# A change to a kernel

A Trainium2 kernel in Tile for eight cores. Each change is traced through the code before it is run; then its result is given, and at the end why.

## The inputs

From the reference program:

~~~python
D_MODEL = 2048
BATCH = 1
SEQ = 256
DEPTH = 2
CHUNK = 64
N_MIXERS = 2
N_ATTN_LAYERS = (DEPTH + 1) // 2
N_GLA_LAYERS = DEPTH // 2
DIFF_HEAD_DIM = 128
DIFF_HEADS = D_MODEL // (2 * DIFF_HEAD_DIM)
Q_BLOCK = 128
GLA_HEADS = 4
GLA_KEY_DIM = D_MODEL // 2
GLA_VAL_DIM = D_MODEL
GLA_DK = GLA_KEY_DIM // GLA_HEADS
GLA_DV = GLA_VAL_DIM // GLA_HEADS
GLA_GATE_RANK = 16
GLA_GATE_TAU = 16.0
D_FF = 4 * D_MODEL
DN_ALPHA = (2.0 * DEPTH) ** 0.25
DN_BETA = (8.0 * DEPTH) ** -0.25
LN_EPS = 1e-5
RMS_EPS = 1e-6
kernel_name = "hybrid_diffattn_gla_deepnorm_encoder"
_drawn_inputs = setup_float32
def setup_float32(seed: int = 0) -> dict:
    key = jax.random.key(0)
    ks = jax.random.split(key, 20)
    D = D_MODEL
    NA, NG = N_ATTN_LAYERS, N_GLA_LAYERS
    def nrm(k, shape, scale):
        return jax.random.normal(k, shape, jnp.float32) * scale
    x = nrm(ks[0], (BATCH, SEQ, D), 1.0)
    qk_cols = 4 * DIFF_HEADS * DIFF_HEAD_DIM
    v_cols = 2 * DIFF_HEADS * DIFF_HEAD_DIM
    attn_w_qkv = jnp.concatenate(
        [nrm(ks[1], (NA, D, qk_cols), D ** -0.5),
         nrm(ks[2], (NA, D, v_cols), D ** -0.5 * DN_BETA)], axis=-1)
    attn_w_o = nrm(ks[3], (NA, v_cols, D), v_cols ** -0.5 * DN_BETA)
    attn_lambda = nrm(ks[4], (NA, 4, DIFF_HEAD_DIM), 0.1)
    attn_subln = 1.0 + nrm(ks[5], (NA, 2 * DIFF_HEAD_DIM), 0.01)
    gla_w_in = jnp.concatenate(
        [nrm(ks[6], (NG, D, 2 * GLA_KEY_DIM), D ** -0.5),
         nrm(ks[7], (NG, D, GLA_VAL_DIM), D ** -0.5 * DN_BETA),
         nrm(ks[8], (NG, D, GLA_VAL_DIM), D ** -0.5),
         nrm(ks[9], (NG, D, GLA_GATE_RANK), D ** -0.5)], axis=-1)
    gla_w_gk2 = nrm(ks[10], (NG, GLA_GATE_RANK, GLA_KEY_DIM), GLA_GATE_RANK ** -0.5)
    gla_b_gk = nrm(ks[11], (NG, GLA_KEY_DIM), 0.01)
    gla_norm = 1.0 + nrm(ks[12], (NG, GLA_DV), 0.01)
    gla_w_o = nrm(ks[13], (NG, GLA_VAL_DIM, D), GLA_VAL_DIM ** -0.5 * DN_BETA)
    mlp_w1 = nrm(ks[14], (DEPTH, D, D_FF), D ** -0.5 * DN_BETA)
    mlp_w2 = nrm(ks[15], (DEPTH, D_FF, D), D_FF ** -0.5 * DN_BETA)
    ln_g = 1.0 + nrm(ks[16], (DEPTH, 2, D), 0.01)
    ln_b = nrm(ks[17], (DEPTH, 2, D), 0.01)
    return {"x": x,
            "attn_w_qkv": attn_w_qkv, "attn_w_o": attn_w_o,
            "attn_lambda": attn_lambda, "attn_subln": attn_subln,
            "gla_w_in": gla_w_in, "gla_w_gk2": gla_w_gk2, "gla_b_gk": gla_b_gk,
            "gla_norm": gla_norm, "gla_w_o": gla_w_o,
            "mlp_w1": mlp_w1, "mlp_w2": mlp_w2,
            "ln_g": ln_g, "ln_b": ln_b}
def setup_float32(seed=0):
    import zlib
    import numpy as np
    out = dict(_drawn_inputs(seed))
    spreads = {}
    factors = {'attn_subln': 8.0, 'gla_b_gk': 8.0, 'gla_norm': 8.0, 'ln_g': 2.692, 'ln_b': 2.732}
    for name, (base, spread) in spreads.items():
        noise = np.random.default_rng([zlib.crc32(name.encode()), seed]).standard_normal(out[name].shape)
        drawn = base * np.exp(spread * noise) if base else spread * noise
        out[name] = __import__('jax').numpy.asarray(drawn.astype(out[name].dtype))
    for name, factor in factors.items():
        out[name] = (out[name] * factor).astype(out[name].dtype)
    return out
def setup_inputs():
    return {k: jnp.asarray(v).astype(jnp.bfloat16) for k, v in setup_float32(0).items()}
~~~

## The kernel

This version passes the check below.

~~~python
import itertools
import math
import concourse.bass as bass
from concourse import mybir
from concourse.masks import make_identity
BF = mybir.dt.bfloat16
F32 = mybir.dt.float32
ALU = mybir.AluOpType
ACTF = mybir.ActivationFunctionType
AX = mybir.AxisListType
GROUPS = [list(range(8))]
ALPHA = (2.0 * 2) ** 0.25
LAM_INIT = 0.8 - 0.6 * math.exp(-0.3 * 0)
LN_EPS = 1e-5
RMS_EPS = 1e-6
D = 2048
KO = 16
def input_shard_spec():
    a = ("core_a", "core_b", "hbm")
    return {
        "attn_w_o": (None, a, None),
        "gla_w_o": (None, a, None),
        "mlp_w1": (None, None, a),
        "mlp_w2": (None, a, None),
        "gla_w_gk2": (None, None, a),
        "gla_b_gk": (None, a),
        "gla_norm": (None, "hbm"),
    }
class Kernel:
    def __init__(self, tc, ins, outs, per, work, work2, mm, sm):
        self.tc, self.nc, self.ins, self.out = tc, tc.nc, ins, outs[0]
        self.per, self.work, self.work2, self.mm, self.sm = per, work, work2, mm, sm
        self.evac_flip = 0
        self.wq_inflight, self.depth, self.hold, self.sent = [], 6, None, None
    def pt(self, shape, dt, name):
        return self.per.tile(shape, dt, name=name, tag=name)
    def load_weights(self):
        nc, ins = self.nc, self.ins
        sp = nc.sync
        x = ins["x"]
        self.x_nat = [self.per.tile([128, D], BF, name=f"xnat{h}", tag=("gk", "gq")[h]) for h in range(2)]
        for c in range(2):
            self.wdma(self.x_nat[0][:, c * 1024:(c + 1) * 1024], x[0, 0:128, c * 1024:(c + 1) * 1024])
        pid = sp.partition_id()
        wqkv = ins["attn_w_qkv"][0].rearrange("(ko p) c -> p ko c", p=128)
        win = ins["gla_w_in"][0].rearrange("(ko p) c -> p ko c", p=128)
        def ld(name, src, shape):
            t = self.pt(shape, BF, name)
            i = 0
            steps = (4, 4, 4, 4) if shape[2] == 128 else (2, 1, 2, 1, 2) if shape[1] == 8 else \
                (4, 4, 4, 4) if self.depth > 4 else (3, 3, 3, 3, 4)
            for step in steps:
                self.wdma(t[:, i:i + step, :], src[:, i:i + step, :])
                i += step
            return t
        self.wq = ld("wq", wqkv[:, :, bass.ds(pid * 256, 256)], [128, KO, 256])
        self.wk = ld("wk", wqkv[:, :, bass.ds(2048 + pid * 256, 256)], [128, KO, 256])
        self.wv = ld("wv", wqkv[:, :, bass.ds(4096 + pid * 256, 256)], [128, KO, 256])
        self.ld, self.pid, self.win = ld, pid, win
        self.wo, self.w1, self.w2 = [None] * 2, [None] * 2, [None] * 2
        self.load_wo(0)
        self.depth = 4
        self.wdma(self.x_nat[1][:, :1024], x[0, 128:256, :1024])
        self.wdma(self.x_nat[1][:, 1024:], x[0, 128:256, 1024:])
        self.load_w1(0)
        self.load_w2(0)
    def wdma(self, out, in_):
        d = self.nc.sync.dma_start(out=out, in_=in_)
        n = self.depth
        if len(self.wq_inflight) >= n:
            self.tc.add_manual_dep(d.ins, self.wq_inflight[-n].ins.name,
                                   mybir.DependencyInfo(mybir.DependencyClass.Sync, mybir.DependencyReason.DATA),
                                   reason="weight stream depth")
        self.wq_inflight.append(d)
        if self.hold is not None:
            self.tc.add_manual_dep(d.ins, self.hold.ins.name,
                                   mybir.DependencyInfo(mybir.DependencyClass.Sync, mybir.DependencyReason.DATA),
                                   reason="exchange before the weight stream")
            self.hold = None
    def load_wo(self, l):
        src = self.ins["attn_w_o" if l == 0 else "gla_w_o"][0].rearrange("(k p) c -> p k c", p=128)
        t = self.pt([128, 4, 2, 512], BF, ("wo0", "wk")[l])
        for n in range(4):
            self.wdma(t[:, n], src[:, :, n * 512:(n + 1) * 512])
        self.wo[l] = t
    def load_w1(self, l, js=range(4)):
        w1 = self.ins["mlp_w1"][l].rearrange("(ko p) c -> p ko c", p=128)
        self.w1[l] = self.w1[l] or [None] * 4
        for j in js:
            self.w1[l][j] = self.ld(f"w1_{j}", w1[:, :, j * 256:(j + 1) * 256], [128, KO, 256])
    def load_w2(self, l, js=range(4)):
        w2 = self.ins["mlp_w2"][l].rearrange("(k p) c -> p k c", p=128)
        self.w2[l] = self.w2[l] or [None] * 4
        for j in js:
            self.w2[l][j] = self.ld(f"w2_{j}", w2[:, :, j * 512:(j + 1) * 512], [128, 8, 512])
    def load_gla(self):
        ld, pid, win = self.ld, self.pid, self.win
        self.gz = self.pt([128, KO, 16], BF, "gz")
        self.wdma(self.gz[:], win[:, :, 6144:6160])
        self.gk = ld("gk", win[:, :, bass.ds(1024 + pid * 128, 128)], [128, KO, 128])
        self.gq = ld("gq", win[:, :, bass.ds(pid * 128, 128)], [128, KO, 128])
        self.gr = ld("gr", win[:, :, bass.ds(4096 + pid * 256, 256)], [128, KO, 256])
        self.gv = ld("gv", win[:, :, bass.ds(2048 + pid * 256, 256)], [128, KO, 256])
        self.load_wo(1)
    def setup(self):
        nc, ins, pt, work = self.nc, self.ins, self.pt, self.work
        nc.scalar.preload_act_table_set("natural_log_exp_and_others")
        self.pair = nc.vector.partition_id() // 2
        vec = self.vec = pt([8, 128], BF, "vec")
        nc.vector.memset(vec[:], 0.0)
        ident = pt([128, 128], BF, "ident")
        make_identity(nc, ident[:])
        self.ident = ident
        q = nc.gpsimd
        lam = self.lam = pt([1, 4, 128], BF, "lam")
        q.dma_start(out=lam[:], in_=ins["attn_lambda"][0:1])
        q.dma_start(out=vec[0:2, :], in_=ins["attn_subln"][0].rearrange("(a p) -> a p", p=128))
        q.dma_start(out=vec[2:4, :], in_=ins["gla_norm"][0].rearrange("(a p) -> a p", p=128))
        q.dma_start(out=vec[4:5, :], in_=ins["gla_b_gk"][0:1])
        lnrow = self.lnrow = work.tile([8, 2, 4, 256], BF, name="lnrow", tag="recv1")
        for i, src in enumerate((ins["ln_g"], ins["ln_b"])):
            q.dma_start(out=lnrow[:, i], in_=src.rearrange("l c (s f) -> s (l c) f", f=256))
        self.causal = pt([128, 128], F32, "causal")
        nc.vector.memset(self.causal[:], 1.0)
        q.affine_select(out=self.causal[:], in_=self.causal[:], pattern=[[1, 128]], compare_op=ALU.is_ge,
                        fill=0.0, base=0, channel_multiplier=-1)
        pidg = q.partition_id()
        x = ins["x"]
        self.res = [None, None]
        for h in range(2):
            r = self.work2.tile([128, 256], BF, name=f"res{h}", tag=f"res{h}")
            for s in range(8):
                q.dma_start(out=r[s * 16:(s + 1) * 16, :],
                            in_=x[0, bass.ds(h * 128 + pidg * 16, 16), s * 256:(s + 1) * 256])
            self.res[h] = r
        self.wgk2 = pt([16, 128], BF, "wgk2")
        q.dma_start(out=self.wgk2[:], in_=ins["gla_w_gk2"][0])
        self.ones_row = pt([1, 128], F32, "ones_row")
        nc.vector.memset(self.ones_row[:], 1.0)
        self.mrow = pt([1, 128], BF, "mrow")
        nc.vector.memset(self.mrow[:, 0:64], 1.0)
        nc.vector.memset(self.mrow[:, 64:128], 0.0)
        self.mcol = pt([1, 256], BF, "mcol")
        nc.vector.memset(self.mcol[:, 0:192], 0.0)
        nc.vector.memset(self.mcol[:, 192:256], -1e30)
        self.ones_b = pt([128, 1], BF, "ones_b")
        nc.vector.memset(self.ones_b[:], 1.0)
        self.ln_eps = pt([128, 1], F32, "ln_eps")
        nc.vector.memset(self.ln_eps[:], LN_EPS)
        self.rms_eps = pt([128, 1], F32, "rms_eps")
        nc.vector.memset(self.rms_eps[:], RMS_EPS)
        self.delta = pt([128, 16], BF, "delta")
        dl32 = self.dl32 = pt([128, 16], F32, "dl32")
        nc.vector.tensor_reduce(out=dl32[:], in_=ident[:].rearrange("p (s t) -> p t s", t=16), axis=AX.X, op=ALU.add)
        nc.vector.tensor_copy(self.delta[:], dl32[:])
        self.sel = pt([128, 240], BF, "sel")
        nc.vector.memset(self.sel[:], 0.0)
        nc.vector.tensor_copy(self.sel[:, 112:128], self.delta[:])
        self.mstat = pt([128, 128], F32, "mstat")
        nc.vector.tensor_scalar(self.mstat[:].rearrange("p (s t) -> p s t", t=16),
                                dl32[:].unsqueeze(1).broadcast_to((128, 8, 16)), 1.0 / D, None, op0=ALU.mult)
        self.expand = pt([8, 8, 16], BF, "expand")
        nc.vector.tensor_copy(self.expand[:], ident[:8, :8].unsqueeze(2).broadcast_to((8, 8, 16)))
    def setup_lam(self):
        nc, pt, lam = self.nc, self.pt, self.lam
        pr = pt([1, 2, 128], F32, "lampr")
        nc.vector.tensor_tensor(pr[:], lam[:, 0::2, :], lam[:, 1::2, :], op=ALU.mult)
        ls = pt([1, 2], F32, "lams")
        nc.vector.tensor_reduce(out=ls[:], in_=pr[:], axis=AX.X, op=ALU.add)
        le = pt([1, 2], F32, "lame")
        nc.scalar.activation(le[:], ls[:], ACTF.Exp)
        self.lamd = pt([1, 1], F32, "lamd")
        nc.vector.scalar_tensor_tensor(self.lamd[:], le[:, 1:2], -LAM_INIT, le[:, 0:1], op0=ALU.add, op1=ALU.subtract)
    def setup2(self):
        nc, pt, sm = self.nc, self.pt, self.sm
        ps = sm.tile([128, 8], BF, name="ps_vec", tag="sm")
        nc.tensor.transpose(ps[:], self.vec[:], self.ident[:8, :8])
        self.cols = pt([128, 8], F32, "cols")
        nc.vector.tensor_copy(self.cols[:], ps[:])
        self.sub = pt([128, 2], F32, "sub")
        nc.vector.tensor_scalar(self.sub[:], self.cols[:, 0:2], 1.0 - LAM_INIT, None, op0=ALU.mult)
        psl = sm.tile([128, 1], F32, name="ps_lam", tag="sm")
        nc.tensor.matmul(psl[:], self.ones_row[:], self.lamd[:], start=True, stop=True)
        self.neglam = pt([128, 1], F32, "neglam")
        nc.vector.tensor_copy(self.neglam[:], psl[:])
    def setup4(self):
        nc, pt, dl32 = self.nc, self.pt, self.dl32
        self.gsel, self.yT = [], []
        for h in range(2):
            g = pt([128, 240], BF, f"gsel{h}")
            nc.gpsimd.memset(g[:], 0.0)
            self.gsel.append(g)
            y = pt([128, 272], BF, f"yT{h}")
            nc.gpsimd.memset(y[:, 256:272], 0.0)
            self.yT.append(y)
        self.pairm = pt([128, 128], F32, "pairm")
        nc.gpsimd.tensor_scalar(self.pairm[:].rearrange("p (s t) -> p s t", t=16),
                                dl32[:].unsqueeze(1).broadcast_to((128, 8, 16)), 1.0, None, op0=ALU.mult)
        pv = self.pairm[:].rearrange("p (a b) -> p a b", b=32)
        nc.gpsimd.affine_select(out=pv, in_=pv, pattern=[[-32, 4], [0, 32]], compare_op=ALU.is_ge, fill=0.0,
                                base=0, channel_multiplier=1)
        nc.gpsimd.affine_select(out=pv, in_=pv, pattern=[[32, 4], [0, 32]], compare_op=ALU.is_ge, fill=0.0,
                                base=31, channel_multiplier=-1)
    def setup3(self):
        nc, pt, sm, expand, lnrow = self.nc, self.pt, self.sm, self.expand, self.lnrow
        lnv = pt([128, 2, 4, 256], BF, "lnv")
        for i in range(2):
            for c in range(2):
                ps = sm.tile([128, 2, 256], F32, name="ps_lnv", tag="sm")
                nc.tensor.matmul(ps[:], expand[:].rearrange("p s t -> p (s t)"), lnrow[:, i, 2 * c:2 * c + 2, :],
                                 start=True, stop=True)
                self.evac(lnv[:, i, 2 * c:2 * c + 2, :], ps[:])
        self.lng = {(i // 2, i % 2): lnv[:, 0, i, :] for i in range(4)}
        self.lnb = {(i // 2, i % 2): lnv[:, 1, i, :] for i in range(4)}
    def rsqrt(self, out, in_, eps, scale=1.0):
        ln = self.work2.tile([128, 1], F32, name="rsln", tag="rsln")
        self.nc.scalar.activation(ln[:], in_, ACTF.Ln, scale=scale, bias=eps)
        self.nc.scalar.activation(out, ln[:], ACTF.Exp, scale=-0.5)
    def evac(self, out, in_, scale=None):
        self.evac_flip ^= 1
        if self.evac_flip:
            if scale is None:
                self.nc.scalar.copy(out, in_)
            else:
                self.nc.scalar.activation(out, in_, ACTF.Copy, scale=scale)
        else:
            if scale is None:
                self.nc.vector.tensor_copy(out, in_)
            else:
                self.nc.vector.tensor_scalar(out, in_, scale, None, op0=ALU.mult)
    def make_xT(self, h):
        nc = self.nc
        if h == 0:
            self.xT = [None, None]
            self.kT = self.pt([128, 2, 256], BF, "kT")
            self.v = self.pt([128, 2, 256], BF, "v")
        xT = self.per.tile([128, KO, 128], BF, name=f"xT{h}", tag=("gv", "gr")[h])
        self.xT[h] = xT
        for g in range(4):
            ps = self.sm.tile([128, 4, 128], BF, name="ps_x", tag="sm")
            for i in range(4):
                ko = g * 4 + i
                nc.tensor.transpose(ps[:, i, :], self.x_nat[h][:, ko * 128:(ko + 1) * 128], self.ident[:])
            self.evac(xT[:, g * 4:(g + 1) * 4, :], ps[:])
    def attn(self, h):
        nc, wk = self.nc, self.work2
        qT = self.pt([128, 2, 128], BF, f"qT{h}")
        for wt, dst in ((self.wq, qT), (self.wk, self.kT[:, :, h * 128:(h + 1) * 128])):
            ps = [self.mm.tile([128, 128], F32, name="ps_k" if wt is self.wk else "ps_q", tag="mm") for _ in range(2)]
            for ko in range(KO):
                for j in range(2):
                    nc.tensor.matmul(ps[j][:], wt[:, ko, j * 128:(j + 1) * 128], self.xT[h][:, ko, :],
                                     start=ko == 0, stop=ko == KO - 1)
                if ko == 7 or h and wt is self.wk and ko in (3, 11):
                    yield
            for j in range(2):
                (nc.vector.tensor_copy if j else nc.scalar.copy)(dst[:, j, :], ps[j][:])
            yield
        nk = 128 * (h + 1)
        sc = 128.0 ** -0.5
        psv = self.mm.tile([128, 256], F32, name="ps_v", tag="mm")
        def vmm(k0):
            for ko in range(k0, k0 + 8):
                nc.tensor.matmul(psv[:], self.xT[h][:, ko, :], self.wv[:, ko, :], start=ko == 0, stop=ko == KO - 1)
        if h:
            vmm(0)
        ps = self.sm.tile([128, 2, nk], F32, name="ps_s", tag="sm")
        for j in (1, 0):
            nc.tensor.matmul(ps[:, j, :], self.mrow[:], self.mcol[:, 256 - nk:], start=True, stop=False)
            nc.tensor.matmul(ps[:, j, :], qT[:, j, :], self.kT[:, j, :nk], start=False, stop=True)
        mx = wk.tile([128, 2], F32, name="mx", tag="mx")
        nmx = wk.tile([128, 2], F32, name="nmx", tag="nmx")
        p = self.work.tile([128, 2, 256], F32, name="p", tag="p")
        sums = wk.tile([128, 2], F32, name="sums", tag="sums")
        nc.vector.tensor_reduce(out=mx[:], in_=ps[:], axis=AX.X, op=ALU.max)
        nc.vector.tensor_scalar(nmx[:], mx[:], -sc, None, op0=ALU.mult)
        for j in (1, 0):
            nc.scalar.activation(p[:, j, :nk], ps[:, j, :], ACTF.Exp, bias=nmx[:, j:j + 1], scale=sc,
                                 accum_out=sums[:, j:j + 1])
        rs = wk.tile([128, 2], F32, name="rs", tag="rs")
        t1 = self.work.tile([128, 256], F32, name="t1", tag="gx")
        nc.vector.reciprocal(rs[:, 1:2], sums[:, 1:2])
        nc.vector.tensor_scalar(t1[:, :nk], p[:, 1, :nk], rs[:, 1:2], self.neglam[:], op0=ALU.mult, op1=ALU.mult)
        nc.vector.reciprocal(rs[:, 0:1], sums[:, 0:1])
        w = wk.tile([128, 256], BF, name="w", tag="w")
        nc.vector.scalar_tensor_tensor(w[:, :nk], p[:, 0, :nk], rs[:, 0:1], t1[:, :nk], op0=ALU.mult, op1=ALU.add)
        yield
        if not h:
            vmm(0)
        vmm(8)
        nc.scalar.copy(self.v[:, h, :], psv[:])
        yield
        psw = self.sm.tile([128, 2, 128], BF, name="ps_w", tag="sm")
        for b in range(h + 1):
            nc.tensor.transpose(psw[:, b, :], w[:, b * 128:(b + 1) * 128], self.ident[:])
        wT = wk.tile([128, 2, 128], BF, name="wT", tag="wT")
        nc.vector.tensor_copy(wT[:, :h + 1, :], psw[:, :h + 1, :])
        yield
        oT = wk.tile([128, 2, 128], BF, name="oT", tag="oT")
        sq = wk.tile([128, 2, 128], BF, name="sq", tag="sq")
        pso = [self.sm.tile([128, 128], F32, name="ps_o", tag="sm") for _ in range(2)]
        for e in range(2):
            for b in range(h + 1):
                nc.tensor.matmul(pso[e][:], self.v[:, b, e * 128:(e + 1) * 128], wT[:, b, :],
                                 start=b == 0, stop=b == h)
        for e, act in ((0, 0), (1, 1), (1, 0), (0, 1)):
            if act:
                nc.scalar.activation(sq[:, e, :], pso[e][:], ACTF.Square, scale=1.0 / 16.0)
            else:
                nc.vector.tensor_scalar(oT[:, e, :], pso[e][:], self.sub[:, e:e + 1], None, op0=ALU.mult)
        yield
        def stats():
            pss = self.sm.tile([128, 1], F32, name="ps_ss", tag="sm")
            for e in range(2):
                nc.tensor.matmul(pss[:], sq[:, e, :], self.ones_b[:], start=e == 0, stop=e == 1)
            return pss
        yield from self.wo_mm(0, h, oT, stats, 0)
        yield
    def part_tile(self):
        return self.work2.tile([128, D], BF, name="part", tag="part")
    def wo_mm(self, l, h, oT, stats, at):
        nc = self.nc
        part, recv = self.part_tile(), self.recv_tile(h)
        self.evac_flip = 0
        cuts = [0, D] if h else [0, 1024, D]
        pairs = [(recv[:, a:b].bitcast(F32), part[:, a:b].bitcast(F32)) for a, b in zip(cuts, cuts[1:])]
        rstd = None
        if l:
            self.rss[h] = self.work2.tile([128, 1], F32, name="rss", tag="rss")
            ss = self.work2.tile([128, 1], F32, name="ss", tag="ss")
            pairs.insert(0, (self.rss[h][:], ss[:]))
        def mms():
            nonlocal rstd
            for i, (n, c0, c) in enumerate(((0, 0, 512), (1, 0, 512), (2, 0, 512), (3, 0, 256), (3, 256, 256))):
                ps = self.mm.tile([128, c], F32, name="ps_wo", tag="mm")
                for e in range(2):
                    nc.tensor.matmul(ps[:], oT[:, e, :], self.wo[l][:, n, e, c0:c0 + c], start=e == 0, stop=e == 1)
                if i == at:
                    pss = stats()
                    if l:
                        nc.vector.tensor_copy(ss[:], pss[:])
                    else:
                        rstd = self.work2.tile([128, 1], F32, name="rstd_a", tag="rstd_a")
                        self.rsqrt(rstd[:], pss[:], self.rms_eps[:])
                self.evac(part[:, n * 512 + c0:n * 512 + c0 + c], ps[:], None if rstd is None else rstd[:])
                if i == 1:
                    yield
        def block():
            return self.tc.collective(replica_groups=GROUPS, shared_outs=[d for d, _ in pairs], sems=len(pairs), stream=h)
        if h:
            yield from mms()
            with block() as cc:
                for w in [self.send_rows(cc, i, d, s) for i, (d, s) in enumerate(pairs)]:
                    w()
        else:
            with block() as cc:
                m = mms()
                next(m)
                waits = [self.send_rows(cc, i, d, s) for i, (d, s) in enumerate(pairs[:-1])]
                yield
                for _ in m:
                    pass
                waits.append(self.send_rows(cc, len(pairs) - 1, *pairs[-1]))
                for w in waits:
                    w()
        self.recv[h] = recv
    def send_rows(self, cc, i, dst, src):
        inc = cc.remote_dma_broadcast_einops(dst, src, remote_sem=cc.sems[i], rearrange="R (S t) c -> S (R t) c")
        self.sent = cc.last_trigger
        return lambda: cc.wait_inc(cc.sems[i], inc, acquire=[dst])
    def recv_tile(self, h):
        return self.work.tile([128, D], BF, name=f"recv{h}", tag=f"recv{h}")
    def a2a(self, h, part, c0=0, c1=D, recv=None):
        recv = recv or self.recv_tile(h)
        dst = recv[:, c0:c1].bitcast(F32)
        with self.tc.collective(replica_groups=GROUPS, shared_outs=[dst], sems=1, stream=h) as cc:
            self.send_rows(cc, 0, dst, part[:, c0:c1].bitcast(F32))()
        return recv
    def reduce(self, h, part):
        tc = self.tc
        dst, src = self.work.tile([128, 256], BF, name=f"rs{h}", tag=f"rs{h}"), part[:, :D]
        with tc.collective(replica_groups=GROUPS, shared_outs=[dst[:]], shared_ins=[src], sems=1, stream=h) as cc:
            (r,) = cc.sems
            inc = cc.remote_dma_broadcast_einops(dst[:], src, remote_sem=r, reduce="R (S t) (s f) -> S (s t) f",
                                                 sizes={"s": 8}, op=ALU.add)
            cc.wait_inc(r, inc, acquire=[dst[:]], acquire_for_writing=[src])
        return dst
    def gla_rstd(self, h):
        nc, wk = self.nc, self.work
        ps = self.sm.tile([128, 1], F32, name="ps_pr", tag="sm")
        nc.tensor.matmul(ps[:], self.pairm[:], self.rss[h][:], start=True, stop=True)
        rstd = self.work2.tile([128, 1], F32, name="rstd_g", tag="rstd_g")
        self.rsqrt(rstd[:], ps[:], self.rms_eps[:])
        nc.vector.tensor_scalar(self.gsel[h][:, 112:128], self.delta[:], rstd[:], None, op0=ALU.mult)
        return self.gsel[h]
    def ln(self, h, l, s, recv, pair=False, last=False, summed=False):
        nc, wk = self.nc, self.work2
        sel = self.sel
        if pair:
            sel = self.gla_rstd(h)
            yield
        if summed:
            ps = recv
        else:
            ps = self.sm.tile([128, 256], F32, name="ps_y", tag="sm")
            for sg in range(8):
                nc.tensor.matmul(ps[:], sel[:, (7 - sg) * 16:(7 - sg) * 16 + 128], recv[:, sg * 256:(sg + 1) * 256],
                                 start=sg == 0, stop=sg == 7)
        pm = self.sm.tile([128, 2], F32, name="ps_m", tag="sm")
        t = wk.tile([128, 256], F32, name="ln_t", tag="ln_t")
        st = wk.tile([128, 2], F32, name="ln_st", tag="ln_st")
        nc.vector.scalar_tensor_tensor(t[:], self.res[h][:], ALPHA, ps[:], op0=ALU.mult, op1=ALU.add,
                                       accum_out=st[:, 0:1])
        sq = self.work.tile([128, 256], F32, name="ln_sq", tag="ln_sq")
        nc.scalar.activation(sq[:], t[:], ACTF.Square, accum_out=st[:, 1:2])
        yield
        nc.tensor.matmul(pm[:], self.mstat[:], st[:], start=True, stop=True)
        ms = wk.tile([128, 2], F32, name="ln_ms", tag="ln_ms")
        nc.vector.tensor_copy(ms[:], pm[:])
        nv = wk.tile([128, 1], F32, name="ln_nv", tag="ln_nv")
        nc.vector.scalar_tensor_tensor(nv[:], ms[:, 0:1], ms[:, 0:1], ms[:, 1:2], op0=ALU.mult, op1=ALU.subtract)
        rstd = wk.tile([128, 1], F32, name="ln_rstd", tag="ln_rstd")
        self.rsqrt(rstd[:], nv[:], self.ln_eps[:], scale=-1.0)
        u = wk.tile([128, 256], F32, name="ln_u", tag="ln_u")
        nc.vector.scalar_tensor_tensor(u[:], t[:], ms[:, 0:1], self.lng[l, s], op0=ALU.subtract, op1=ALU.mult)
        y = wk.tile([128, 256], BF, name="ln_y", tag="ln_y")
        nc.vector.scalar_tensor_tensor(y[:], u[:], rstd[:], self.lnb[l, s], op0=ALU.mult, op1=ALU.add)
        if last:
            self.gather_out(h, y)
            yield
            return
        yield
        pt = self.sm.tile([128, 2, 128], BF, name="ps_t", tag="sm")
        for j in range(2):
            nc.tensor.transpose(pt[:, j, :], y[:, j * 128:(j + 1) * 128], self.ident[:])
        yT = self.yT[h]
        nc.vector.tensor_copy(yT[:, :256], pt[:].rearrange("p a b -> p (a b)"))
        width = 256
        if (l, s) == (0, 1):
            width = 272
            yield
            pz = self.sm.tile([16, 16], F32, name="ps_z", tag="sm")
            for ko in range(KO):
                b = (ko % 2) * 128 + (ko // 2) * 16
                nc.tensor.matmul(pz[:], self.gz[:, ko, :], yT[:, b:b + 16], start=ko == 0, stop=ko == KO - 1)
            nc.vector.tensor_copy(yT[:16, 256:272], pz[:])
        self.g[h] = self.gather(h, yT, width)
        yield
        res = wk.tile([128, 256], F32, name=f"res{h}", tag=f"res{h}")
        nc.vector.scalar_tensor_tensor(res[:], u[:], rstd[:], self.lnb[l, s], op0=ALU.mult, op1=ALU.add)
        self.res[h] = res
        yield
    def gather(self, h, src, width):
        tc = self.tc
        g = self.work.tile([128, 8, 272], BF, name=f"g{h}", tag=f"g{h}")
        dst = g[:, :, :width]
        with tc.collective(replica_groups=GROUPS, shared_outs=[dst], sems=1, stream=h) as cc:
            (r,) = cc.sems
            inc = cc.remote_dma_broadcast_einops(dst, src[:, :width], remote_sem=r, repeat="R p f -> S p R f")
            self.sent = cc.last_trigger
            cc.wait_inc(r, inc, acquire=[dst])
        return g
    def gather_out(self, h, y):
        tc = self.tc
        o = self.work.tile([128, D], BF, name=f"out{h}", tag=f"recv{h}")
        dst = [o[:, i * 1024:(i + 1) * 1024] for i in range(2)]
        with tc.collective(replica_groups=GROUPS, shared_outs=dst, sems=2, stream=h) as cc:
            inc = [cc.remote_dma_broadcast_einops(dst[i].rearrange("p (s f) -> p s f", f=256),
                                                  y[i * 64:(i + 1) * 64, :], remote_sem=cc.sems[i], sizes={"s": 4},
                                                  repeat="R (s t) f -> S (R t) s f") for i in range(2)]
            for i in range(2):
                cc.wait_inc(cc.sems[i], inc[i], acquire=[dst[i]])
        for i, q in enumerate((self.nc.sync, self.nc.scalar if h else self.nc.sync)):
            q.dma_start(out=self.out[0, h * 128:(h + 1) * 128, i * 1024:(i + 1) * 1024], in_=dst[i])
    @staticmethod
    def hview(g, ko):
        sg, j = ko // 2, ko % 2
        return g[:, :, j * 128 + sg * 16:j * 128 + sg * 16 + 16]
    def mlp1(self, h, l, g, f1T):
        nc, wk = self.nc, self.work
        for q in range(4):
            ps = self.mm.tile([128, 2, 8, 16], F32, name="ps_f1", tag="mm")
            for b in range(2):
                w = self.w1[l][q]
                for ko in range(KO):
                    nc.tensor.matmul(ps[:, b], w[:, ko, b * 128:b * 128 + 128], self.hview(g, ko),
                                     start=ko == 0, stop=ko == KO - 1)
                if b == 0:
                    yield
            r = self.work2.tile([128, 256], BF, name="relu", tag="relu")
            nc.scalar.activation(r[:], ps[:].rearrange("p a b c -> p (a b c)"), ACTF.Relu)
            nc.vector.tensor_tensor(f1T[:, q * 2:(q + 1) * 2, :].rearrange("p a b -> p (a b)"), r[:], r[:], op=ALU.mult)
            yield
    def mlp2(self, h, l, f1T, part, split):
        nc = self.nc
        self.evac_flip = 0
        def block(n, c0, c):
            ps = self.mm.tile([128, c], F32, name="ps_f2", tag="mm")
            for b in range(8):
                nc.tensor.matmul(ps[:], f1T[:, b, :], self.w2[l][n][:, b, c0:c0 + c], start=b == 0, stop=b == 7)
                if b == 3 and n < 3:
                    yield
            self.evac(part[:, n * 512 + c0:n * 512 + c0 + c], ps[:])
        for n in range(3):
            yield from block(n, 0, 512)
            if n < 2:
                yield
        if not split:
            yield
            yield from block(3, 0, 256)
            yield
            yield from block(3, 256, 256)
            self.recv[h] = self.reduce(h, part)
            yield
            return
        recv = self.recv_tile(h)
        pairs = [(recv[:, a:b].bitcast(F32), part[:, a:b].bitcast(F32)) for a, b in ((0, 1536), (1536, D))]
        with self.tc.collective(replica_groups=GROUPS, shared_outs=[d for d, _ in pairs], sems=2, stream=h) as cc:
            waits = [self.send_rows(cc, 0, *pairs[0])]
            yield
            yield from block(3, 0, 256)
            yield
            yield from block(3, 256, 256)
            waits.append(self.send_rows(cc, 1, *pairs[1]))
            for w in waits:
                w()
        self.recv[h] = recv
        yield
    def mlp(self, h, l, g):
        part = self.part_tile()
        f1T = self.work2.tile([128, 8, 128], BF, name="f1T", tag="f1T")
        yield from self.mlp1(h, l, g, f1T)
        if l == 0 and h == 1:
            self.load_w1(1, [0, 1, 2])
        yield from self.mlp2(h, l, f1T, part, h == 1)
    def proj(self, ps, w, c0, g, half):
        for ko in range(half * 8, half * 8 + 8):
            self.nc.tensor.matmul(ps, w[:, ko, c0:c0 + 128], self.hview(g, ko), start=ko == 0, stop=ko == KO - 1)
    def keep_warm(self, n):
        ps = self.sm.tile([128, 128], F32, name="ps_warm", tag="sm")
        for _ in range(n):
            self.nc.tensor.matmul(ps[:], self.ident[:], self.ident[:], start=True, stop=True)
    def gla(self, h, g):
        nc, wk, sm, mm = self.nc, self.work, self.sm, self.mm
        fl = "p a b c -> p (a b c)"
        f2 = "p a b -> p (a b)"
        act, dve, pe = nc.scalar, nc.vector, nc.tensor
        psg = sm.tile([128, 8, 16], F32, name="ps_g", tag="sm")
        pe.matmul(psg[:], self.wgk2[:], g[:16, :, 256:272], start=True, stop=True)
        psk = mm.tile([128, 8, 16], F32, name="ps_gk", tag="mm")
        self.proj(psk[:], self.gk, 0, g, 0)
        gb = self.cols[:, 4:5]
        a = wk.tile([128, 128], F32, name="ga", tag="ga")
        mn = wk.tile([128, 128], F32, name="gx", tag="gx")
        act.activation(a[:], psg[:].rearrange(f2), ACTF.Abs, bias=gb)
        act.activation(a[:], a[:], ACTF.Exp, scale=-1.0)
        act.activation(a[:], a[:], ACTF.Ln, bias=1.0)
        dve.tensor_scalar(mn[:], psg[:].rearrange(f2), gb, 0.0, op0=ALU.add, op1=ALU.min)
        yield
        self.proj(psk[:], self.gk, 0, g, 1)
        bs = wk.tile([128, 128], F32, name="gbs", tag="gbs")
        dve.tensor_tensor_scan(bs[:], mn[:], a[:], 0.0, op0=ALU.add, op1=ALU.subtract)
        bias = wk.tile([128, 3], F32, name="gbias", tag="gbias")
        dve.tensor_scalar(bias[:, 1:2], bs[:, 63:64], 1.0 / 16, None, op0=ALU.mult)
        dve.tensor_scalar(bias[:, 0:1], bs[:, 63:64], -1.0 / 16, None, op0=ALU.mult)
        if h == 0:
            dve.tensor_scalar(bias[:, 2:3], bs[:, 127:128], 1.0 / 16, None, op0=ALU.mult)
        yield
        psq = mm.tile([128, 8, 16], F32, name="ps_gq", tag="mm")
        self.proj(psq[:], self.gq, 0, g, 0)
        eq = wk.tile([128, 128], F32, name="geq", tag="geq")
        ek = wk.tile([128, 128], F32, name="gek", tag="gek")
        es = wk.tile([128, 128], F32, name="ges", tag="ges")
        act.activation(ek[:], bs[:], ACTF.Exp, bias=bias[:, 1:2], scale=-1.0 / 16)
        act.activation(eq[:], bs[:], ACTF.Exp, bias=bias[:, 0:1], scale=1.0 / 16)
        if h == 0:
            act.activation(es[:], bs[:], ACTF.Exp, bias=bias[:, 2:3], scale=-1.0 / 16)
        else:
            act.activation(es[:], bs[:], ACTF.Exp, scale=1.0 / 16)
        yield
        self.proj(psq[:], self.gq, 0, g, 1)
        kinv = wk.tile([128, 128], BF, name="kinv", tag="kinv")
        qd = wk.tile([128, 128], BF, name="qd", tag="qd")
        dve.tensor_tensor(kinv[:], psk[:].rearrange(f2), ek[:], op=ALU.mult)
        dve.scalar_tensor_tensor(qd[:], psq[:].rearrange(f2), 1.0 / 16, eq[:], op0=ALU.mult, op1=ALU.mult)
        if h == 0:
            self.kst = self.pt([128, 128], BF, "kst")
            dve.tensor_tensor(self.kst[:], psk[:].rearrange(f2), es[:], op=ALU.mult)
        else:
            qi = wk.tile([128, 128], BF, name="qi", tag="qi")
            dve.scalar_tensor_tensor(qi[:], psq[:].rearrange(f2), 1.0 / 16, es[:], op0=ALU.mult, op1=ALU.mult)
        yield
        psr = [mm.tile([128, 8, 16], F32, name="ps_gr", tag="mm") for _ in range(2)]
        sg = wk.tile([128, 2, 128], F32, name="gsg", tag="gsg")
        sr = wk.tile([128, 2, 128], F32, name="gsr", tag="gsr")
        def silu(e, stage):
            r, t = psr[e][:].rearrange(f2), sg[:, e, :]
            if stage == 0:
                act.activation(t, r, ACTF.Abs)
                act.activation(t, t, ACTF.Exp, scale=-1.0)
                act.activation(t, t, ACTF.Ln, bias=1.0)
            elif stage == 1:
                dve.scalar_tensor_tensor(t, r, 0.0, t, op0=ALU.min, op1=ALU.subtract)
                act.activation(t, t, ACTF.Exp)
            else:
                dve.scalar_tensor_tensor(sr[:, e, :], r, self.cols[:, 2 + e:3 + e], t, op0=ALU.mult, op1=ALU.mult)
        width = 128 * (h + 1)
        ap = wk.tile([128, 256], BF, name="gap", tag="gap")
        ar = wk.tile([128, 8, 256], BF, name="gar", tag="gar")
        def scores():
            psa = sm.tile([128, width], F32, name="ps_at", tag="sm")
            pe.matmul(psa[:, :128], kinv[:], qd[:], start=True, stop=True)
            if h:
                pe.matmul(psa[:, 128:], self.kst[:], qi[:], start=True, stop=True)
            dve.tensor_tensor(ap[:, :128], psa[:, :128], self.causal[:], op=ALU.mult)
            if h:
                dve.tensor_copy(ap[:, 128:], psa[:, 128:])
            dst = ar[:, :, :width]
            with self.tc.collective(replica_groups=GROUPS, shared_outs=[dst], sems=1, stream=h) as cc:
                inc = cc.remote_dma_broadcast_einops(dst, ap[:, :width], remote_sem=cc.sems[0], repeat="R p f -> S p R f")
                cc.wait_inc(cc.sems[0], inc, acquire=[dst])
        self.proj(psr[0][:], self.gr, 0, g, 0)
        yield
        self.proj(psr[0][:], self.gr, 0, g, 1)
        if h == 0:
            scores()
        silu(0, 0)
        yield
        self.proj(psr[1][:], self.gr, 128, g, 0)
        if h == 0:
            silu(0, 1)
        yield
        self.proj(psr[1][:], self.gr, 128, g, 1)
        yield
        psv = [mm.tile([128, 8, 16], F32, name="ps_gv", tag="mm") for _ in range(2)]
        self.proj(psv[0][:], self.gv, 0, g, 0)
        if h:
            scores()
            silu(0, 1)
        else:
            silu(0, 2)
            silu(1, 0)
        yield
        self.proj(psv[0][:], self.gv, 0, g, 1)
        vT = wk.tile([128, 2, 128], BF, name="gvT", tag="gvT")
        act.copy(vT[:, 0, :], psv[0][:].rearrange(f2))
        if h:
            silu(0, 2)
            silu(1, 0)
        yield
        self.proj(psv[1][:], self.gv, 128, g, 0)
        if h:
            silu(1, 1)
        yield
        self.proj(psv[1][:], self.gv, 128, g, 1)
        act.copy(vT[:, 1, :], psv[1][:].rearrange(f2))
        yield
        v = self.gvn[h] = self.pt([128, 256], BF, f"gvn{h}")
        for e in range(2):
            psvt = sm.tile([128, 128], BF, name="ps_vt", tag="sm")
            pe.transpose(psvt[:], vT[:, e, :], self.ident[:])
            (act.copy if e else dve.tensor_copy)(v[:, e * 128:(e + 1) * 128], psvt[:])
        if h == 0:
            silu(1, 1)
            self.keep_warm(8)
        silu(1, 2)
        at = wk.tile([128, 256], BF, name="gat", tag="gat")
        slot = [ar[:, bass.ds(self.pair * 2 + i, 1), :width].rearrange("p a f -> p (a f)") for i in range(2)]
        dve.tensor_tensor(at[:, :width], slot[0], slot[1], op=ALU.add)
        yield
        og = self.work2.tile([128, 2, 128], BF, name="oT", tag="oT")
        sq = self.work2.tile([128, 2, 128], BF, name="sq", tag="sq")
        pso = [sm.tile([128, 128], F32, name="ps_go", tag="sm") for e in range(2)]
        def out(e):
            if h:
                pe.matmul(pso[e][:], self.gvn[0][:, e * 128:(e + 1) * 128], at[:, 128:], start=True, stop=False)
            pe.matmul(pso[e][:], v[:, e * 128:(e + 1) * 128], at[:, :128], start=h == 0, stop=True)
            dve.tensor_tensor(og[:, e, :], pso[e][:], sr[:, e, :], op=ALU.mult)
        out(0)
        yield
        out(1)
        if h == 0:
            self.keep_warm(6)
        for e in range(2):
            act.activation(sq[:, e, :], pso[e][:], ACTF.Square, scale=512.0 ** -0.5)
        yield
        def stats():
            pss = sm.tile([128, 1], F32, name="ps_ss", tag="sm")
            for e in range(2):
                pe.matmul(pss[:], sq[:, e, :], self.ones_b[:], start=e == 0, stop=e == 1)
            return pss
        yield from self.wo_mm(1, h, og, stats, 1)
        if h == 0:
            self.hold = self.sent
            self.load_w1(1, [3])
        yield
def weave(main, *sides):
    n = 0
    pending = sorted(((at, k) for k, (_, ats) in enumerate(sides) for at in ats))
    for _ in main:
        n += 1
        while pending and pending[0][0] <= n:
            next(sides[pending.pop(0)[1]][0], None)
    for gen, _ in sides:
        for _ in gen:
            pass
def kernel(tc, ins, outs):
    E = mybir.EngineType
    with tc.sbuf_pool(name="per", bufs=1) as per, tc.sbuf_pool(name="work", bufs=1) as work, \
            tc.sbuf_pool(name="work2", bufs=2) as work2, \
            tc.psum_pool(name="mm", bufs=4) as mm, tc.psum_pool(name="sm", bufs=4) as sm, \
            tc.manual_schedule(engines={E.PE, E.Activation, E.DVE, E.SP}):
        K = Kernel(tc, ins, outs, per, work, work2, mm, sm)
        K.g, K.recv, K.rss, K.gvn = [None, None], [None, None], [None, None], [None, None]
        recv = K.recv
        K.load_weights()
        K.setup()
        K.make_xT(0)
        K.setup_lam()
        K.setup4()
        at = K.attn(0)
        next(at)
        next(at)
        K.setup2()
        for _ in at:
            pass
        K.setup3()
        K.make_xT(1)
        at = K.attn(1)
        c = K.ln(0, 0, 0, recv[0])
        next(at)
        next(c)
        next(at)
        next(c)
        for _ in range(3):
            next(at)
        next(c)
        next(at)
        next(c)
        K.load_gla()
        next(at)
        next(at)
        def sideB():
            yield from at
            yield from K.ln(1, 0, 0, recv[1])
        weave(K.mlp(0, 0, K.g[0]), (sideB(), [2, 3, 4, 5, 9, 11, 13, 14]))
        weave(K.mlp(1, 0, K.g[1]), (K.ln(0, 0, 1, recv[0], summed=True), [6, 8, 10, 11, 12]))
        ga, gb = K.gla(0, K.g[0]), None
        lb = K.ln(1, 0, 1, recv[1])
        weave(itertools.islice(ga, 12), (itertools.islice(lb, 4), [6, 8, 11, 12]))
        for _ in ga:
            pass
        def sideA():
            next(lb)
            yield from K.ln(0, 1, 0, recv[0], pair=True)
        def sideA2():
            la = sideA()
            for _ in range(4):
                next(la)
                yield
            K.hold = K.sent
            K.load_w2(1)
            for _ in la:
                yield
        gb = K.gla(1, K.g[1])
        weave(itertools.islice(gb, 12), (sideA2(), [1, 3, 5, 8, 9]))
        def sideB():
            yield from gb
            yield from K.ln(1, 1, 0, recv[1], pair=True)
        weave(K.mlp(0, 1, K.g[0]), (sideB(), [1, 2, 3, 4, 5, 8, 9, 11, 13, 14]))
        weave(K.mlp(1, 1, K.g[1]), (K.ln(0, 1, 1, recv[0], last=True, summed=True), [5, 7]))
        for _ in K.ln(1, 1, 1, recv[1], last=True):
            pass
~~~

## The check

Each version is built for the chip and then run in the instruction-level simulator with its race detector on. The run must end, and the outputs must be finite and agree with the reference within bounds. A version can fail by a data race, a semaphore race, a deadlock, NaN or inf, wrong values, a read of memory that it has not written, or a refusal by the build. The simulator fills memory that was never written with NaN and refuses most reads of bytes that still belong to an earlier tile. Tile gives a tile its slot at its first write; tiles of one tag take their slots in the order in which the code first writes them, while other ready work may be reordered; a deadlock over slots is found when the kernel is built.

## Change 1, to the kernel above

~~~diff
--- before.py
+++ after.py
@@ -38,9 +38,9 @@
         nc, ins = self.nc, self.ins
         sp = nc.sync
         x = ins["x"]
-        self.x_nat = [self.per.tile([128, D], BF, name=f"xnat{h}", tag=("gk", "gq")[h]) for h in range(2)]
+        self.x_nat = self.per.tile([128, D], BF, name="xnat", tag="gk")
         for c in range(2):
-            self.wdma(self.x_nat[0][:, c * 1024:(c + 1) * 1024], x[0, 0:128, c * 1024:(c + 1) * 1024])
+            self.wdma(self.x_nat[:, c * 1024:(c + 1) * 1024], x[0, 0:128, c * 1024:(c + 1) * 1024])
         pid = sp.partition_id()
         wqkv = ins["attn_w_qkv"][0].rearrange("(ko p) c -> p ko c", p=128)
         win = ins["gla_w_in"][0].rearrange("(ko p) c -> p ko c", p=128)
@@ -60,8 +60,6 @@
         self.wo, self.w1, self.w2 = [None] * 2, [None] * 2, [None] * 2
         self.load_wo(0)
         self.depth = 4
-        self.wdma(self.x_nat[1][:, :1024], x[0, 128:256, :1024])
-        self.wdma(self.x_nat[1][:, 1024:], x[0, 128:256, 1024:])
         self.load_w1(0)
         self.load_w2(0)
     def wdma(self, out, in_):
@@ -129,9 +127,8 @@
         self.res = [None, None]
         for h in range(2):
             r = self.work2.tile([128, 256], BF, name=f"res{h}", tag=f"res{h}")
-            for s in range(8):
-                q.dma_start(out=r[s * 16:(s + 1) * 16, :],
-                            in_=x[0, bass.ds(h * 128 + pidg * 16, 16), s * 256:(s + 1) * 256])
+            q.dma_start(out=r[:].rearrange("(s t) f -> s t f", t=16),
+                        in_=x[0, bass.ds(h * 128 + pidg * 16, 16), :].rearrange("t (s f) -> s t f", f=256))
             self.res[h] = r
         self.wgk2 = pt([16, 128], BF, "wgk2")
         q.dma_start(out=self.wgk2[:], in_=ins["gla_w_gk2"][0])
@@ -205,11 +202,13 @@
         nc, pt, sm, expand, lnrow = self.nc, self.pt, self.sm, self.expand, self.lnrow
         lnv = pt([128, 2, 4, 256], BF, "lnv")
         for i in range(2):
+            ps = [self.mm.tile([128, 2, 256], F32, name="ps_lnv", tag="mm") for c in range(2)]
             for c in range(2):
-                ps = sm.tile([128, 2, 256], F32, name="ps_lnv", tag="sm")
-                nc.tensor.matmul(ps[:], expand[:].rearrange("p s t -> p (s t)"), lnrow[:, i, 2 * c:2 * c + 2, :],
+                nc.tensor.matmul(ps[c][:], expand[:].rearrange("p s t -> p (s t)"), lnrow[:, i, 2 * c:2 * c + 2, :],
                                  start=True, stop=True)
-                self.evac(lnv[:, i, 2 * c:2 * c + 2, :], ps[:])
+            yield
+            for c in range(2):
+                self.evac(lnv[:, i, 2 * c:2 * c + 2, :], ps[c][:])
         self.lng = {(i // 2, i % 2): lnv[:, 0, i, :] for i in range(4)}
         self.lnb = {(i // 2, i % 2): lnv[:, 1, i, :] for i in range(4)}
     def rsqrt(self, out, in_, eps, scale=1.0):
@@ -228,40 +227,49 @@
                 self.nc.vector.tensor_copy(out, in_)
             else:
                 self.nc.vector.tensor_scalar(out, in_, scale, None, op0=ALU.mult)
-    def make_xT(self, h):
+    def make_xT(self):
         nc = self.nc
-        if h == 0:
-            self.xT = [None, None]
-            self.kT = self.pt([128, 2, 256], BF, "kT")
-            self.v = self.pt([128, 2, 256], BF, "v")
-        xT = self.per.tile([128, KO, 128], BF, name=f"xT{h}", tag=("gv", "gr")[h])
-        self.xT[h] = xT
+        self.kT = self.pt([128, 2, 256], BF, "kT")
+        self.v = self.pt([128, 2, 256], BF, "v")
+        xT = self.xT = self.per.tile([128, KO, 128], BF, name="xT", tag="gv")
         for g in range(4):
             ps = self.sm.tile([128, 4, 128], BF, name="ps_x", tag="sm")
             for i in range(4):
                 ko = g * 4 + i
-                nc.tensor.transpose(ps[:, i, :], self.x_nat[h][:, ko * 128:(ko + 1) * 128], self.ident[:])
+                nc.tensor.transpose(ps[:, i, :], self.x_nat[:, ko * 128:(ko + 1) * 128], self.ident[:])
             self.evac(xT[:, g * 4:(g + 1) * 4, :], ps[:])
+    def own_xT(self):
+        self.ps_xo = self.sm.tile([128, 2, 128], BF, name="ps_xo", tag="sm")
+        for j in range(2):
+            self.nc.tensor.transpose(self.ps_xo[:, j, :], self.res[1][:, j * 128:(j + 1) * 128], self.ident[:])
+    def gather_x(self):
+        yT = self.yT[1]
+        self.nc.vector.tensor_copy(yT[:, :256], self.ps_xo[:].rearrange("p a b -> p (a b)"))
+        self.g[1] = self.gather(1, yT, 256)
     def attn(self, h):
         nc, wk = self.nc, self.work2
         qT = self.pt([128, 2, 128], BF, f"qT{h}")
+        shape = [128, 8, 16] if h else [128, 128]
+        def xT(ko):
+            return self.hview(self.g[1], ko) if h else self.xT[:, ko, :]
         for wt, dst in ((self.wq, qT), (self.wk, self.kT[:, :, h * 128:(h + 1) * 128])):
-            ps = [self.mm.tile([128, 128], F32, name="ps_k" if wt is self.wk else "ps_q", tag="mm") for _ in range(2)]
+            ps = [self.mm.tile(shape, F32, name="ps_k" if wt is self.wk else "ps_q", tag="mm") for _ in range(2)]
             for ko in range(KO):
                 for j in range(2):
-                    nc.tensor.matmul(ps[j][:], wt[:, ko, j * 128:(j + 1) * 128], self.xT[h][:, ko, :],
+                    nc.tensor.matmul(ps[j][:], wt[:, ko, j * 128:(j + 1) * 128], xT(ko),
                                      start=ko == 0, stop=ko == KO - 1)
                 if ko == 7 or h and wt is self.wk and ko in (3, 11):
                     yield
             for j in range(2):
-                (nc.vector.tensor_copy if j else nc.scalar.copy)(dst[:, j, :], ps[j][:])
+                src = ps[j][:].rearrange("p a b -> p (a b)") if h else ps[j][:]
+                (nc.vector.tensor_copy if j else nc.scalar.copy)(dst[:, j, :], src)
             yield
         nk = 128 * (h + 1)
         sc = 128.0 ** -0.5
         psv = self.mm.tile([128, 256], F32, name="ps_v", tag="mm")
         def vmm(k0):
             for ko in range(k0, k0 + 8):
-                nc.tensor.matmul(psv[:], self.xT[h][:, ko, :], self.wv[:, ko, :], start=ko == 0, stop=ko == KO - 1)
+                nc.tensor.matmul(psv[:], xT(ko), self.wv[:, ko, :], start=ko == 0, stop=ko == KO - 1)
         if h:
             vmm(0)
         ps = self.sm.tile([128, 2, nk], F32, name="ps_s", tag="sm")
@@ -284,6 +292,8 @@
         nc.vector.reciprocal(rs[:, 0:1], sums[:, 0:1])
         w = wk.tile([128, 256], BF, name="w", tag="w")
         nc.vector.scalar_tensor_tensor(w[:, :nk], p[:, 0, :nk], rs[:, 0:1], t1[:, :nk], op0=ALU.mult, op1=ALU.add)
+        if not h:
+            self.gather_x()
         yield
         if not h:
             vmm(0)
@@ -715,22 +725,29 @@
         recv = K.recv
         K.load_weights()
         K.setup()
-        K.make_xT(0)
+        K.make_xT()
         K.setup_lam()
         K.setup4()
         at = K.attn(0)
         next(at)
         next(at)
         K.setup2()
+        K.own_xT()
+        for _ in range(5):
+            next(at)
+        lv = K.setup3()
+        next(lv)
+        next(at)
+        next(lv)
         for _ in at:
             pass
-        K.setup3()
-        K.make_xT(1)
+        for _ in lv:
+            pass
         at = K.attn(1)
         c = K.ln(0, 0, 0, recv[0])
         next(at)
+        next(at)
         next(c)
-        next(at)
         next(c)
         for _ in range(3):
             next(at)
~~~

### Trace

1. The hunks in order.
 - `load_weights`: one `x_nat` of [128, 2048] bf16 in tag `gk`. Tag `gq` loses its early tenant, and rows 128–255 of `x` are no longer loaded there.
 - `setup`: eight DMAs per `h` into `res{h}` become one, with a split view on both sides.
 - `setup3`: becomes a generator. `ps_lnv` moves from tag `sm` to tag `mm`, two tiles live per `i`.
 - `make_xT`: one half only, tag `gv`; tag `gr` loses its early tenant.
 - New `own_xT` and `gather_x`: `ps_xo` in `sm`, `yT[1]`, tag `g1`, one more collective on stream 1.
 - `attn(1)`: reads `hview(self.g[1], ko)`, with PSUM shape [128, 8, 16].
 - `kernel`: reordered calls.

2. Layout of the gathered half. `res[1]` partition s*16+t holds token 128+pid*16+t, columns s*256 to s*256+255. `own_xT` transposes columns j*128 to j*128+127, so `ps_xo[f, j, s*16+t]` is feature s*256+j*128+f. `gather_x` flattens it to column j*128+s*16+t, and the gather writes `g[p, R, col]` for each source R.
 - `hview`, ko=0: sg=0, j=0, columns 0–15, features 0–127.
 - ko=7: sg=3, j=1, columns 176–191, features 3*256+128 = 896 = 7*128 onwards.
 - ko=15: sg=7, j=1, columns 240–255, features from 1920.
 The free order is R*16+t, the token order. Q, K and V get the same values as from the removed `xT1`.

3. Do the names exist before their reads? `yT[1]` is made in `setup4`, called before `attn(0)`. `K.g` is set before `load_weights`. `gather_x` runs in the fifth step of `attn(0)`, after `own_xT`, which follows step 2. `self.g[1]` is set long before `attn(1)` starts. Columns 256–271 of `g1` stay unwritten in this gather, but `hview` ends at column 255.

4. Operands of `attn(1)`. For Q and K the moving operand is [128, 8, 16] with steps 272 and 1, and the output is [128, 8, 16]; `proj` has the same pairing. For V, `nc.tensor.matmul(psv[:], xT(ko), self.wv[:, ko, :], ...)` makes `hview` the stationary operand: 128 columns in eight runs of 16. Is that legal? The Trainium skill describes an operand as one start address with step/count pairs, partitions from dim 0, and both later dims here stay inside the partition. Its fast-weight-load condition on column step governs speed. The count is 8*16 = 128 = M. Nothing printed forbids it; the builder's own shape test is not printed.

5. The merged DMA: `out=r[:].rearrange("(s t) f -> s t f", t=16)`. Dim 0 steps 16 partitions, count 8; dim 1 steps one partition, count 16. The DRAM side is [8, 16, 256] with steps 256, 2048, 1, so element order agrees: (s, t, f) goes to partition s*16+t, the same as the eight old DMAs. Does the second partition dim land correctly? The Trainium skill's DMA page warns that an SBUF-side pattern whose non-leading dim steps whole partitions mis-addresses on the chip, the partition being taken from dim 0 only. Taken literally, partition 1 would stay unwritten and `own_xT` would read it. Against this, 8 steps of 16 rows around 16 steps of one row is a single uniform run of 128 rows, and as [row, 128], [1, 256] it has only a leading partition dim, while the DRAM side may keep three dims. Whether the lowering folds the pair is not in the printed lines. This place stays open.

6. `mm` slots (four). First writes in order: q0, q1, k0, k1, v, lnv0a, lnv0b, lnv1a, lnv1b, then wo0 to wo4. Steps 3–7 of `attn(0)` finish before the first `next(lv)`, so K and V have been copied out in code order. The first `next(lv)` writes lnv0a and lnv0b; step 8 uses only `sm`; the second `next(lv)` evacuates them and writes lnv1a and lnv1b. Those two live until `for _ in lv`, after all of `attn(0)`. Can wo0 to wo4 pass through the other two slots? wo0 and wo1 take them; wo2 takes whichever frees when wo0 is evacuated, an evacuation issued before wo2's matmuls and depending on `stats` in `sm`, not on lnv1. Slots come from a free pool, so wo2 need not wait for lnv1a. No cycle follows.

7. `sm` slots. `ps_vec` and `ps_lam` are copied inside `setup2`. `ps_xo` is then held over K and `ps_s`, and is read right after `w`. At most two long-lived tiles stand among four slots. The DVE copy waits only on PE transposes issued earlier.

8. Stream 1 and tag `g1`. The order is gather of x, `attn(1)` output exchange, then the gather of `ln(1, 0, 0)`. The second `g1` tile is first written after every `hview` read of the first in program order, and `shared_outs=[dst]` with `acquire=[dst]` is what later `g1` gathers use for peers. `yT[1]` is rewritten only in `ln(1, 0, 0)`, and that copy needs the stream-1 exchange of `attn(1)`, which needs the x gather from every peer. So every core has received the x data before the source bytes change.

9. `lnrow` shares tag `recv1`. Its last reads are the `i=1` matmuls of the second `next(lv)`; `recv1` is first claimed in `attn(1)`. `self.lng` is set when `lv` is exhausted, before the first `next(c)`. With `next(at)` twice and then `next(c)` twice, Q is copied out before the norm starts; the later calls are unchanged.

10. Weight tags: `gk` and `gv` are reloaded by `load_gla`, after the last reads of `x_nat` in `make_xT` and of `xT` in `attn(0)`. `gq` and `gr` are then simply first used there. The dropped loads only shorten `wq_inflight`, whose depth test uses its length.

11. Weighing. Layout, slots, streams and lifetimes close. The riskiest new access is the one-DMA fill of `res{h}`, whose partitions span two dims; the closing argument is that `"(s t) f -> s t f"` keeps the order of one contiguous 128-partition run, so the destination named is exactly the old one. If that pair is not folded, reading unwritten partitions of `res[1]` would be the first failure. The stationary strided view comes second. A narrow pass is the forecast.

Verdict before the run: it passes the check (chance of passing: 56 in 100).

### Result

The version was refused by the build.

~~~text
AssertionError: matmul: the stationary operand (lhsT) lowers to [[2176, 128], [272, 8], [1, 16]], which must be a [K, M] pattern with exactly one free dimension (got 3 dims including the partition dim); slice or rearrange lhsT so its free dims merge (the compiler back end: "RHS AP can only have one free dimension")
~~~

## Trying a fix

Step 4 asked whether `hview` may be stationary in `vmm` and wrongly leaned towards yes. The message's [2176, 128] is the partition dim, 2176 = 8*272 being the row of `g1`; [272, 8], [1, 16] are the two free dims, unmergeable because 272 is not 16. Only `vmm` has this slip. V needs a packed copy, first written before `load_gla` claims tag `gr`.

~~~diff
--- before.py
+++ after.py
@@ -253,4 +253,10 @@
         def xT(ko):
             return self.hview(self.g[1], ko) if h else self.xT[:, ko, :]
+        xs = self.xT
+        if h:
+            xs = self.per.tile([128, KO, 128], BF, name="xT1", tag="gr")
+            for j in range(2):
+                nc.vector.tensor_copy(xs[:, j::2, :].rearrange("p s (r t) -> p s r t", t=16),
+                                      self.g[1][:, :, j * 128:(j + 1) * 128].rearrange("p r (s t) -> p s r t", t=16))
         for wt, dst in ((self.wq, qT), (self.wk, self.kT[:, :, h * 128:(h + 1) * 128])):
             ps = [self.mm.tile(shape, F32, name="ps_k" if wt is self.wk else "ps_q", tag="mm") for _ in range(2)]
@@ -270,5 +276,5 @@
         def vmm(k0):
             for ko in range(k0, k0 + 8):
-                nc.tensor.matmul(psv[:], xT(ko), self.wv[:, ko, :], start=ko == 0, stop=ko == KO - 1)
+                nc.tensor.matmul(psv[:], xs[:, ko, :], self.wv[:, ko, :], start=ko == 0, stop=ko == KO - 1)
         if h:
             vmm(0)
~~~

Each V operand becomes [128, 128] with one unit-step free dim, and block ko = 2*s+j receives columns j*128+s*16+t of every source r. Tag `gr` already held a tile of this size with its last reads at the same steps, so space and slot order should hold. New risks are the copy with three free dims and a wait on VectorE for the gather. The merged DMA into `res{h}` and the two held `ps_lnv` tiles remain untested and weigh most. Chance of passing: 66 in 100.

The patched version was refused by the build.

~~~text
ValueError: I-208: the build refuses the DMA traced at kernel.py:130. Dim 1 of its destination access pattern on res0_207, [[4096, 8], [256, 16], [1, 256]] ([step, count] in elements), steps 1 partition, but only dim 0's step may select partitions of SB. Step partitions in dim 0 only: reorder the other side of the copy instead, or issue one DMA for each step of dim 1.
~~~

### A second try, on top of the first

The first fault is gone: the build no longer names `lhsT`. It now refuses a DMA that the `lhsT` refusal had hidden, although `setup` is called before `attn(1)`; likely this check runs after the code is traced. Step 5 left this place open. A row of `res0` is 256 elements, so [4096, 8] steps 16 partitions for s, [256, 16] steps one partition for t, and [1, 256] is f. The pair is not folded into [256, 128]. The change's single `q.dma_start` with `"(s t) f -> s t f"` set it off, for both `h`. The source steps 256 for s and 2048 for t, so its pair cannot merge. One DMA per s has partitions in dim 0 only, needs 8 DMAs where one per t needs 16, and is the form that passed before.

~~~diff
--- before.py
+++ after.py
@@ -128,6 +128,7 @@
         for h in range(2):
             r = self.work2.tile([128, 256], BF, name=f"res{h}", tag=f"res{h}")
-            q.dma_start(out=r[:].rearrange("(s t) f -> s t f", t=16),
-                        in_=x[0, bass.ds(h * 128 + pidg * 16, 16), :].rearrange("t (s f) -> s t f", f=256))
+            for s in range(8):
+                q.dma_start(out=r[s * 16:(s + 1) * 16, :],
+                            in_=x[0, bass.ds(h * 128 + pidg * 16, 16), s * 256:(s + 1) * 256])
             self.res[h] = r
         self.wgk2 = pt([16, 128], BF, "wgk2")
~~~

The eight DMAs per `h` are those of the passing kernel, so each destination has 16 partitions in dim 0 and the refusal cannot recur; `res{h}` holds the same tokens for `own_xT`. What remains untested: the packed copy `xT1`, the extra gather on stream 1, and the two `ps_lnv` tiles held in `mm` while the last steps of `attn(0)` run. The slot count of `mm` is the largest risk. Chance of passing: 72 in 100.

The patched version passed the check.

The passing run shows that both refusals are gone and that `xT1` and the eight DMAs satisfy the check; it was not run on a chip. The patch cures both faults. It gives up the merged DMA and a free tag `gr`, and later VectorE work now queues behind the x gather at the start of `attn(1)`. No other place to mend shows.

## Why change 1 failed

The rule comes from the first message: lhsT must be a `[K, M]` pattern with exactly one free dimension. The Q and K matmuls use the same view as the moving operand, and the message objects only to lhsT. In the kernel before the change, `self.xT[h][:, ko, :]` was contiguous, 128 elements at step 1.

The second rule comes from the second message: on the SBUF side of a DMA only dim 0's step may select partitions. Before the change each slice `r[s * 16:(s + 1) * 16, :]` kept it.

On a chip. The build refuses this version, so no program exists and nothing reaches a chip.

The trace in hindsight. Step 4 found the deciding operand and let it pass, with only the caveat that the builder's shape test is not printed. It said "Nothing printed forbids it". Legality was inferred from the general operand layout; the `proj` precedent it cited covers only the Q and K matmuls, where `hview` is the moving operand.

The printed code gave a strong hint: every earlier `hview` use (`mlp1`, `proj`) is moving, and the stationary operands are weights or slices with one free dim. The Trainium skill also gives a weight load a single column step, for fast weight load, and step 4 set this aside as a matter of speed. Step 11 ranked this view second.

Step 5 found the second fault and left it open, and step 11 ranked it first but closed it with "keeps the order of one contiguous 128-partition run". That is true of the destination alone; the build did not fold the pair. The failure that step 11 foresaw was a read of unwritten partitions, while in fact the build refused the DMA. The page that step 5 cited already gave the rule for the partition dim, and the patched version has eight DMAs per `res` tile again.

Step 8 says that `yT[1]` is rewritten only in `ln(1, 0, 0)`. That is false, since `ln(1, 0, 1)` and `ln(1, 1, 0)` rewrite it too; both come later, so the step's conclusion about the x data stands.

Step 6's list of `mm` tiles and step 2's column arithmetic recount correctly.

To carry over. When a change feeds a strided gather view to a matmul, establish which argument is lhsT and work out its free dims: 8 blocks of 16 at step 272 do not merge into one, though the same view is accepted as the moving operand. When it merges DMAs, keep the SBUF side's partitions in dim 0 alone, and do not count on a split pair being folded back.
